# A change to a kernel

A Trainium2 kernel in Tile for eight cores. Each change is traced through the code before it is run; then its result is given, and at the end why.

## The inputs

From the reference program:

~~~python
D_MODEL = 1024
BATCH = 1
SEQ = 1024
DEPTH = 2
DEC_BATCH = 1
DEC_SEQ = 512
PAST_LEN = 128
N_META = 16
HEAD_DIM = 64
BLOCK = 128
WINDOW = 128
ROPE_THETA = 10000.0
EPS = 1e-6
NEG_INF = -1e30
A_WIDTH = D_MODEL // 2
A_HEADS = A_WIDTH // HEAD_DIM
A_KV_HEADS = A_HEADS // 4
A_GROUP = A_HEADS // A_KV_HEADS
B_WIDTH = D_MODEL - A_WIDTH
B_VDIM = 2 * HEAD_DIM
B_HEADS = B_WIDTH // B_VDIM
MIX_WIDTH = A_WIDTH + B_WIDTH
A_Q = A_HEADS * HEAD_DIM
A_KV = A_KV_HEADS * HEAD_DIM
B_QK = 2 * B_HEADS * HEAD_DIM
IN_SIZES = (A_Q, A_KV, A_KV, A_WIDTH, B_QK, B_QK, B_WIDTH, B_WIDTH)
IN_WIDTH = A_Q + 2 * A_KV + A_WIDTH + 2 * B_QK + 2 * B_WIDTH
kernel_name = 'hymba_style_window_gqa_diff_attn_encoder'
_drawn_inputs = setup_float32
def setup_float32(seed: int = 0) -> dict:
    key = jax.random.key(0)
    ks = jax.random.split(key, 14)
    f32 = jnp.float32
    return {
        'x_prompt': jax.random.normal(ks[0], (BATCH, SEQ, D_MODEL), f32),
        'x_sample': jax.random.normal(ks[1], (DEC_BATCH, DEC_SEQ, D_MODEL), f32),
        'meta_tokens': jax.random.normal(ks[2], (N_META, D_MODEL), f32),
        'w_in': jax.random.normal(ks[3], (DEPTH, D_MODEL, IN_WIDTH), f32) * D_MODEL ** -0.5,
        'w_out': jax.random.normal(ks[4], (DEPTH, MIX_WIDTH, D_MODEL), f32) * MIX_WIDTH ** -0.5,
        'pre_norm_g': 1.0 + 0.02 * jax.random.normal(ks[5], (DEPTH, D_MODEL), f32),
        'post_norm_g': 1.0 + 0.02 * jax.random.normal(ks[6], (DEPTH, D_MODEL), f32),
        'sink_logits': 0.5 * jax.random.normal(ks[7], (DEPTH, A_HEADS), f32),
        'lambda_q1': 0.1 * jax.random.normal(ks[8], (DEPTH, HEAD_DIM), f32),
        'lambda_k1': 0.1 * jax.random.normal(ks[9], (DEPTH, HEAD_DIM), f32),
        'lambda_q2': 0.1 * jax.random.normal(ks[10], (DEPTH, HEAD_DIM), f32),
        'lambda_k2': 0.1 * jax.random.normal(ks[11], (DEPTH, HEAD_DIM), f32),
        'subln_g': 1.0 + 0.02 * jax.random.normal(ks[12], (DEPTH, B_VDIM), f32),
    }
def setup_float32(seed=0):
    import zlib
    import numpy as np
    out = dict(_drawn_inputs(seed))
    spreads = {}
    factors = {}
    for name, (base, spread) in spreads.items():
        noise = np.random.default_rng([zlib.crc32(name.encode()), seed]).standard_normal(out[name].shape)
        drawn = base * np.exp(spread * noise) if base else spread * noise
        out[name] = __import__('jax').numpy.asarray(drawn.astype(out[name].dtype))
    for name, factor in factors.items():
        out[name] = (out[name] * factor).astype(out[name].dtype)
    return out
def setup_inputs():
    return {k: jnp.asarray(v).astype(jnp.bfloat16) for k, v in setup_float32(0).items()}
~~~

## The kernel

This version passes the check below. Parts that the changes do not touch are left out, as marked.

~~~python
import math
from contextlib import ExitStack
import numpy as np
import ml_dtypes
import concourse.bass as bass
from concourse import mybir
from concourse.libnrt import PhysicalAddress, get_dma_mask_from_physical, logical_to_physical_core_id
F32 = mybir.dt.float32
BF = mybir.dt.bfloat16
ALU = mybir.AluOpType
ACTF = mybir.ActivationFunctionType
AX = mybir.AxisListType
# ... lines 13 to 63 left out
def emit(tc, ins, outs, tabs, safe, flag):
    tab_d, cst_d, mm_d = tabs
    nc = tc.nc
    V, A, P, G = nc.vector, nc.scalar, nc.tensor, nc.gpsimd
# ... lines 68 to 75 left out
    with tc.sbuf_pool(name="const", bufs=1) as cp, \
# ... lines 77 to 84 left out
        def misc(name, dt=F32):
            return pp.tile([128, 512 if dt == F32 else 1024], dt, name=name, tag="misc", bufs=1)
        A.preload_act_table_set(LOADSETS)
        with tc.manual_schedule():
            ends = {}
            def open_gather():
                ends["P"] = wp.tile([128, 8, 1024], BF, name="ea", tag="w_aq")
                ends["S"] = wp.tile([64, 8, 1024], BF, name="eb", tag="w_ag") if safe else wp.tile([128, 4, 1024], BF, name="eb", tag="w_bk")
# ... lines 93 to 119 left out
            def count():
                okb = ap.tile([128, 8], BF, name="okb")
                V.tensor_copy(okb[:], oka[:, :, 0])
                pf = misc("pflag")
# ... lines 124 to 206 left out
            epst = cp.tile([128, 2], F32, name="epst")
            V.memset(epst[:, 0:1], EPS)
            V.memset(epst[:, 1:2], 1.0)
# ... lines 210 to 213 left out
            def vectors(r0, r1):
                pv = misc(f"pvec{r0}", BF)
# ... lines 216 to 239 left out
            PAs = {s: ap.tile([128, FS[s] // 16 if s == "P" else 4, 3, 128], BF, name=f"PA{s}") for s in "PS"}
# ... lines 241 to 246 left out
            for s, x, n in (("S", xb, 68), ("P", xa, 128)):
# ... lines 248 to 254 left out
                A.activation(sq[s][:], ptv, ACTF.Square)
                V.tensor_tensor(hT[s][:], ptv, g_b, ALU.mult)
                V.tensor_copy(xT[s][:], ptv)
            def rsqrt(out, in_, n, nparts=128, tmp=None):
                t = out if tmp is None else tmp
                A.activation(t, in_, ACTF.Ln, bias=epst[0:nparts, 0:1], scale=1.0 / n)
                A.activation(out, t, ACTF.Exp, scale=-0.5)
# ... lines 262 to 266 left out
            def small_vectors():
# ... lines 268 to 274 left out
                A.activation(lsum[:], lsum[:], ACTF.Exp)
# ... lines 276 to 279 left out
            rstd, cs, rtk, ys = {}, {}, {}, {}
            def layer(l, tail=None):
                if tail:
                    oP, g1, ogA, owner_diff0, owner_TB0 = tail
                def prenorm(s, l=l):
                    F = FS[s]
                    pss = misc(f"pss{s}{l}")
# ... lines 287 to 306 left out
                def rope(src, n, outf, s, name):
                    F = FS[s]
                    raw = dp.tile([128, 4, F], BF, name=name + "raw", tag="raw" + s)
                    A.activation(raw[:, 0:src.shape[1], :], src, ACTF.Copy)
# ... lines 311 to 321 left out
                if True:
# ... lines 323 to 329 left out
                    done = {}
                    def stage_kv(s):
                        t = proj(big(f"pkv{s}{l}")[:, 0, :], W["kv", l], 2 if s == "S" else 1, s)
                        F = FS[s]
                        def out_ak(t1, t2, raw):
                            akc = dp.tile([128, F], BF, name=f"akc{s}{l}", tag=f"akc{s}", bufs=1)
                            V.tensor_tensor(akc[:], t1[:, 0, :], t2[:, 0, :], ALU.add)
                            V.tensor_copy(sndk[s][0:64, 0:4, :], akc[0:64, :].unsqueeze(1).to_broadcast([64, 4, F]))
                            V.tensor_copy(sndk[s][0:64, 4:8, :], akc[64:128, :].unsqueeze(1).to_broadcast([64, 4, F]))
                            if s == "S":
                                avc = dp.tile([128, F], BF, name=f"avc{l}", tag="avc", bufs=1)
                                V.tensor_tensor(avc[:], raw[:, 1, :], rstd[s], ALU.mult)
                                V.tensor_copy(sav[:, 0:4, :], avc[0:64, :].unsqueeze(1).to_broadcast([64, 4, F]))
                                V.tensor_copy(sav[:, 4:8, :], avc[64:128, :].unsqueeze(1).to_broadcast([64, 4, F]))
                                a2a(rav[:], sav[:])
                        return rope(t, 1, out_ak, s, f"ak{s}{l}")
                    def stage_bk(s):
                        t = proj(big(f"pbk{s}{l}")[:, 0, :], W["bk", l], 4, s)
                        def out_bk(t1, t2, raw):
                            V.tensor_tensor(sndk[s][64:128, 0::2, :], t1[0:64], t2[0:64], ALU.add)
                            done["k", s] = V.tensor_tensor(sndk[s][64:128, 1::2, :], t1[64:128], t2[64:128], ALU.add)
                            a2a(K[s][:], sndk[s][:])
                        return rope(t, 4, out_bk, s, f"bk{s}{l}")
                    def stage_q(s, h):
                        nm = "aq" if h == 0 else "bq"
                        t = proj(big(f"pq{h}{s}{l}")[:, 0, :], W[nm, l], 4, s)
                        def out_q(t1, t2, raw):
                            for e in range(2):
                                r = slice(64 * e, 64 * e + 64)
                                done["q" + str(h), s] = V.tensor_tensor(sndq[s][64 * h:64 * h + 64, e::2, :], t1[r], t2[r], ALU.add)
                            r = slice(64 * h, 64 * h + 64)
                            a2a(Q["AB"[h], s][r], sndq[s][r])
                        return rope(t, 4, out_q, s, f"q{h}{s}{l}")
                    def stage_v(s):
                        t = big(f"pv{s}{l}")
                        F = FS[s]
                        if s == "S":
                            tv = proj(t[:, 0, :], W["bv", l], 4, s)
                        else:
                            for k in range(8):
                                P.matmul(t[:, 1, 0:128], hT[s][:, k, :], W["kv", l][:, k, 128:256], start=(k == 0), stop=(k == 7))
                            for k in range(8):
                                P.matmul(t[:, 0, :], hT[s][:, k, :], W["bv", l][:, k, :], start=(k == 0), stop=(k == 7))
                        def fin():
                            if s == "S":
                                V.tensor_tensor(sbv[:, 0::2, :], tv, rstd[s].unsqueeze(1).to_broadcast([128, 4, F]), ALU.mult)
                                done["v", s] = V.tensor_copy(sbv[:, 1::2, :], sbv[:, 0::2, :])
                                a2a(rbv[:], sbv[:])
                                return
                            sv = sndv[:].rearrange("p (a b) f -> p a b f", b=4)
                            avt = t[:, 1, 0:128].rearrange("p (a d) -> p a d", d=64).unsqueeze(2).to_broadcast([128, 2, 4, 64])
                            A.activation(sv[:, :, :, 129:193], avt, ACTF.Copy, scale=rtk[s])
                            bvt = t[:, 0, :].rearrange("p (a d) -> p a d", d=128)
                            A.activation(sndv[:, 0::2, 0:128], bvt, ACTF.Copy, scale=rtk[s])
                            done["v", s] = V.tensor_copy(sndv[:, 1::2, 0:128], sndv[:, 0::2, 0:128])
                            a2a(rvP[:], sndv[:])
                        return fin
                    gate = {}
                    def gate_mm(s, h, pool):
                        F = FS[s]
                        box = []
                        def piece(k0, n):
                            if not box:
                                box.append(pool(f"pg{h}{s}{l}"))
                                if h == 0:
                                    gate[s] = dp.tile([128, 8, F], BF, name=f"gate{s}{l}", tag=f"gate{s}", bufs=1)
                            w = W["ag" if h == 0 else "bg", l]
                            for k in range(k0, k0 + n):
                                for i in range(4):
                                    P.matmul(box[0][:, i * F:(i + 1) * F], w[:, k, 128 * i:128 * i + 128], hT[s][:, k, :],
                                             start=(k == 0 and i == 0), stop=(k == 7), skip_group_check=True)
                        n = 2 if s == "P" else 4
                        return [lambda k0=k0: piece(k0, n) for k0 in range(0, 8, n)], box
                    def gate_fin(s, h, box):
                        F = FS[s]
                        z = dp.tile([128, 4, F], BF, name=f"z{s}{l}{h}", tag="z" + s)
                        e = dp.tile([128, 4, F], F32, name=f"e{s}{l}{h}", tag="e" + s, bufs=2 if s == "S" else 1)
                        sg = dp.tile([128, 4, F], BF, name=f"sg{s}{l}{h}", tag="sg" + s)
                        def f0():
                            t = box[0][:, 0:4 * F].rearrange("p (i t) -> p i t", t=F)
# ... lines 410 to 419 stand in the diff
                            V.tensor_tensor(gate[s][:, 4 * h:4 * h + 4, :], sg[:], z[:], ALU.mult)
                        return [f0, f1, f2, f3]
                    def gate_steps(s, h, pool=misc):
                        mm, box = gate_mm(s, h, pool)
                        fin = []
                        def f(i):
                            if not fin:
                                fin.extend(gate_fin(s, h, box))
                            fin[i]()
                        return mm + [lambda i=i: f(i) for i in range(4)]
                    Kx = ap.tile([128, 640], BF, name=f"Kx{l}", tag="Kx")
                    rvx = ap.tile([128, 640], BF, name=f"rvx{l}", tag="rvx")
                    rax = ap.tile([64, 640], BF, name=f"rax{l}", tag="rax")
                    def unpack(dst, src, n):
                        V.tensor_copy(dst[:, 0:512].rearrange("p (r t) -> p r t", t=64), src[0:n, :, 0:64])
                        V.tensor_copy(dst[:, 512:640].rearrange("p (r t) -> p r t", t=16), src[0:n, :, 52:68])
                    def unpack_S():
                        unpack(Kx, K["S"], 128)
                        unpack(rax, rav, 64)
                        unpack(rvx, rbv, 128)
                    def operands_S():
                        for j0, n in ((0, 4), (4, 1)):
                            pt = acc(f"pvt{l}{j0}", BF)
                            ptv = pt[:].rearrange("p (c t) -> p c t", t=256)
                            for i in range(n):
                                c = slice(128 * (j0 + i), 128 * (j0 + i) + 128)
                                P.transpose(ptv[:, i, 0:128], rvx[:, c], ident)
                                P.transpose(ptv[:, i, 128:192], rax[:, c], ident[0:64, 0:64])
                            if j0 == 0:
                                A.activation(VBs[:, 0:4, 0:128], ptv[:, :, 0:128], ACTF.Copy)
                                V.tensor_copy(VAs[:, 0:4, 0:64], ptv[:, :, 128:192])
                            else:
                                for i in range(2):
                                    V.tensor_scalar(VBs[:, 4 + i, 0:128], ptv[:, 0, 0:128], vm[:, i:i + 1], None, ALU.mult)
                                    V.tensor_scalar(VAs[:, 4 + i, 0:64], ptv[:, 0, 128:192], vm[:, i:i + 1], None, ALU.mult)
                    NB = {"P": 8, "S": 4}
                    def ksrc(s, j):
                        if j == NB[s]:
                            return Kx[:, 512:640]
                        return K["P"][:, j, :] if s == "P" else Kx[:, 128 * j:128 * j + 128]
                    def vsrc(h, s, j):
                        t = VAs if h == "A" else VBs
                        if j == NB[s]:
                            return t[:, 4 + (s == "S"), :]
                        if s == "S":
                            return t[:, j, :]
                        return rvP[:, j, 129:194] if h == "A" else rvP[:, j, 0:129]
                    def qsrc(h, s, b0, b1):
                        q = Q[h, s]
                        return q[:, b0:b1, :] if s == "P" else q[:, 2 * b0:2 * b1, 0:64]
                    rls = RL[:, l, :]
                    so = {}
                    def put(s, half, dst0, dst1, src, rl, n):
                        d = src.shape[-1]
                        rlb = rl.unsqueeze(2).to_broadcast([128, n, d])
                        t = so[half, s]
                        def mul(o, a, b):
                            if half == "A":
                                return V.tensor_tensor(o, a, b, ALU.mult)
                            return V.scalar_tensor_tensor(o, a, mulB[0:a.shape[0], l:l + 1], b, ALU.mult, ALU.mult)
                        if s == "P":
                            m = mul(t[:, dst0:dst1, :], src, rlb)
                        else:
                            mul(t[:, 2 * dst0:2 * dst1:2, :], src[0:64], rlb[0:64])
                            m = V.scalar_tensor_tensor(t[:, 2 * dst0 + 1:2 * dst1:2, :], src[64:128], mulB[64:128, l:l + 1], rlb[64:128], ALU.mult, ALU.mult) \
                                if half == "B" else mul(t[:, 2 * dst0 + 1:2 * dst1:2, :], src[64:128], rlb[64:128])
                        done["o" + half, s] = m
                    def send_o(s, half):
                        dst = (ra if half == "A" else rb)[s]
                        return a2a(dst[0:128 if s == "P" else 64], so[half, s][:])
                    esq, MB = {}, {}
                    def masked(t, h, s, j):
                        nb = NB[s]
                        if h == "A" and j < nb:
                            b0, b1 = max(j - 1, 0), min(j + 2, nb)
                            d0 = b0 - (j - 1)
                            tw = t[:, 0, 0:384].rearrange("p (d t) -> p d t", t=128)
                            P.matmul(tw[:, 0::2, :], ident, masks, start=True, stop=False, skip_group_check=True)
                            P.matmul(tw[:, d0:d0 + b1 - b0, :], ksrc(s, j), qsrc("A", s, b0, b1), start=False, stop=True, skip_group_check=True)
                            return tw[:, d0:d0 + b1 - b0, :], b0, b1
# ... lines 500 to 507 left out
                    def maxima(h, s):
# ... lines 509 to 526 left out
                        if h == "A":
                            esq[s] = dp.tile([128, 8], F32, name=f"esq{s}{l}", tag="esq")
                            A.activation(esq[s][:, 0:nb], mb[:, 0:nb], ACTF.Exp, scale=-SC, bias=sinkf[:, l:l + 1])
# ... lines 530 to 532 left out
                    def steps_A(s):
                        nb = NB[s]
                        ro = 0 if s == "P" else 8
                        so["A", s] = dp.tile([128 if s == "P" else 64, 8, 64], BF, name=f"soA{s}{l}", tag=f"soA{s}", bufs=1)
# ... lines 537 to 548 left out
                        def scores(j0):
# ... lines 550 to 561 left out
                            A.activation(PA[:, j0:j0 + 2].rearrange("p j d t -> p j (d t)"), t[:, :, 0:384], ACTF.Exp, scale=SC)
# ... lines 563 to 566 left out
                        def scores_m():
# ... lines 568 to 575 left out
                            A.activation(PAm[:], t[:, 0:ng, :].rearrange("p a t -> p (a t)"), ACTF.Exp, scale=SC)
# ... lines 577 to 590 left out
                    def steps_B(s):
# ... lines 592 to 596 left out
                        def scores(j):
# ... lines 598 to 608 left out
                            A.activation(pb[:, 0:nb * 128], t[:, 0:nb // 4, :].rearrange("p a t -> p (a t)"), ACTF.Exp, scale=SC)
                            pbs[j] = pb
                        def outputs(j):
# ... lines 612 to 626 left out
                            if j == nb and s == "P":
                                rlm = dp.tile([128, 8], F32, name=f"rlm{l}", tag="rlm")
                                V.tensor_scalar(rlm[:], rls[:, ro:ro + 8], mulB[:, l:l + 1], None, ALU.mult)
                                for i in range(3):
                                    A.activation(so["B", s][:, 3 + i, :], accs[1][:, 129 * i:129 * i + 128], ACTF.Copy, scale=rlm[:, 3 + i:4 + i])
# ... lines 632 to 645 left out
                    def step_metas():
                        groups = []
                        esm = es if not safe else dp.tile([16, 4], F32, name="esm", tag="esm")
                        def safe_scores():
# ... lines 650 to 653 left out
                            for p in range(2):
                                ms = misc(f"ms{p}")
# ... lines 656 to 676 left out
                                if p == 0:
# ... lines 678 to 686 left out
                                    A.activation(esm[:], mbm[:], ACTF.Exp, scale=-SC, bias=sinkf[0:16, l:l + 1])
                            A.activation(PQ[:, 0:288], ms[:, 0:288], ACTF.Exp, scale=SC)
                        def scores():
                            if safe:
                                return safe_scores()
                            ms = misc("ms")
# ... lines 693 to 703 left out
                            A.activation(PQ[:, 0:288], ms[:, 0:288], ACTF.Exp, scale=SC)
# ... lines 705 to 751 left out
                    def owner_TA(s):
                        n = 128
                        og[s] = dp.tile([128, 8, FS[s]], BF, name=f"og{s}{l}", tag=f"og{s}", bufs=1)
                        pt = misc(f"pta{s}{l}", BF)
# ... lines 756 to 760 left out
                    def owner_TB(s):
                        n = 128
                        pt = misc(f"ptb{s}{l}", BF)
                        ptv = pt[:].rearrange("p (c t) -> p c t", t=128)
                        for c in range(4):
                            P.transpose(ptv[:, c, 0:n], ow[s][0:n, c, :], ident[0:n, 0:n])
                        return lambda: V.tensor_tensor(og[s][:, 4:8, 0:n], ptv[:, 0:4, 0:n], gate[s][:, 4:8, 0:n], ALU.mult)
                    def owner_T(s):
                        n = FS[s] if (l == 0 or s == "P") else 64
                        og[s] = dp.tile([128, 8, FS[s]], BF, name=f"og{s}{l}", tag=f"og{s}", bufs=1)
                        pt = misc(f"pt{s}{l}", BF)
# ... lines 772 to 780 left out
                    class Out:
# ... lines 782 to 793 left out
                        def half(self, b, k0):
                            F = self.F
                            if k0 == 0:
                                self.bank = misc(f"po{self.s}{self.l}{b}")[:, 0:4 * F].rearrange("p (c t) -> p c t", t=F)
# ... lines 798 to 803 left out
                        def square(self, b, t):
                            A.activation(self.sq[:, 4 * b:4 * b + 4, :], t, ACTF.Square)
# ... lines 806 to 816 left out
                        def total(self):
                            s, l, F = self.s, self.l, self.F
                            pso = misc(f"pso{s}{l}")
# ... lines 820 to 825 left out
                        def part(self, i):
# ... lines 827 to 834 left out
                            if l == 0:
                                A.activation(sq[s][:, c, :], x1[:, c, :], ACTF.Square)
                                V.tensor_tensor(hT[s][:, c, :], x1[:, c, :], vecb[:, 8 + c.start:8 + c.stop].unsqueeze(2).to_broadcast([128, 4, F]), ALU.mult)
                        def fin(self):
# ... lines 839 to 844 left out
                            for c in h:
                                V.tensor_tensor(x1[:, c, 0:F], self.pog[:, c, :], xo[:, c, 0:F], ALU.add)
                                A.activation(sq[s][:, c, :], x1[:, c, :], ACTF.Square)
# ... lines 848 to 850 left out
                    def to_tokens(dst, s, pool=acc):
                        n = 128 if s == "P" else 64
                        pt = pool("x1t" + s, BF)
                        for c in range(8):
                            P.transpose(pt[0:n, 128 * c:128 * c + 128], xT[s][:, c, 0:n], ident)
                        return lambda: V.tensor_copy(dst[:], pt[0:n, :])
                    def out1():
                        wo = W["out", 1]
                        ys["P"] = ap.tile([128, 1024], BF, name="yP")
                        t = [acc(f"py{h}") for h in range(2)]
                        def mms(h, k0):
                            for k in range(k0, k0 + 4):
                                P.matmul(t[h][:], og["P"][:, k, :], wo[:, k, 512 * h:512 * h + 512], start=(k == 0), stop=(k == 7))
                        mms(0, 0), mms(1, 0)
                        return lambda: out1b(t, mms)
                    def out1b(t, mms):
                        mms(0, 4)
                        mms(1, 4)
                        yss = dp.tile([128, 2], F32, name="yss", tag="yss")
                        jk = dp.tile([128, 1024], BF, name="jkP", tag="pb", bufs=3)
                        yn = dp.tile([128, 1024], BF, name="ynP", tag="yn", bufs=1)
                        for h in range(2):
                            A.activation(jk[:, 512 * h:512 * h + 512], t[h][:], ACTF.Square, accum_out=yss[:, h:h + 1])
                        V.tensor_tensor(yn[:, 0:512], t[0][:], pgb[:, 0:512], ALU.mult)
                        V.tensor_tensor(yss[:, 0:1], yss[:, 0:1], yss[:, 1:2], ALU.add)
                        rsqrt(yss[:, 0:1], yss[:, 0:1], 1024)
                        V.tensor_tensor(yn[:, 512:1024], t[1][:], pgb[:, 512:1024], ALU.mult)
                        def half(h):
                            c = slice(512 * h, 512 * h + 512)
                            V.scalar_tensor_tensor(ys["P"][:, c], yn[:, c], yss[:, 0:1], x1s["P"][:, c], ALU.mult, ALU.add)
                        return half
                    def run(items):
                        pend = []
                        for it in list(items) + [None] * 3:
                            new = [it() if it else None]
                            pend = [f for f in [g() for g in pend] + new if callable(f)]
                    def k_(f, *a):
                        return lambda: f(*a)
                    def with_loads(f, args, key, *loads):
                        def go():
                            g = f(*args)
                            def h():
                                r = g()
                                for nm in loads:
                                    for d in (load_wout(l) if nm == "out" else load_w(l, nm)):
                                        after(d, done[key])
                                return r
                            return h
                        return go
                    attn = steps_A("S") + steps_B("S")
                    if l == 0:
                        prenorm("S"), prenorm("P")
                        def opS():
                            operands_S()
                            A.activation(es[:], sinkt[:], ACTF.Exp)
                        last = []
                        def q1S():
                            unpack_S()
                            return stage_q("S", 1)
                        run([k_(stage_kv, "S"), k_(stage_kv, "P"), k_(stage_bk, "S"), k_(stage_bk, "P"),
                             k_(stage_q, "S", 0), k_(stage_q, "P", 0), with_loads(stage_v, ("S",), ("v", "S"), "ag"), k_(stage_v, "P"),
                             q1S, lambda: last.append(with_loads(stage_q, ("P", 1), ("q1", "P"), "bg", "out")()), small_vectors, opS])
                        def loads1():
                            for nm in ("kv", "bk", "aq", "bv"):
                                after(load_w(1, nm)[0], done["oA", "P"])
                        attn += step_metas() + steps_A("P") + steps_B("P")
                        extra, gp = {}, {}
                        def put_at(i, *fs):
                            for j, f in enumerate(fs):
                                extra.setdefault(i + j, []).append(f)
                        def at(k, f):
                            def go():
                                gp[k] = f()
                            return go
                        put_at(0, last[0])
                        put_at(5, *gate_steps("S", 0))
                        gP0 = gate_steps("P", 0)
                        put_at(0, *gP0[0:5])
                        put_at(12, *gate_steps("S", 1))
                        put_at(16, loads1)
                        dS = diff_steps("S")
                        put_at(14, *dS)
# ... lines 933 to 942 stand in the diff
                        g1 = gate_fin("P", 1, box)
                        ogA = owner_TA("P")
                        after(load_w(1, "bq")[0], done["oB", "P"])
                        stack.close()
                        opened.append(open_collective(1))
                        oP = Out("P")
                        return oP, g1, ogA, owner_diff, owner_TB
                    else:
                        g1[0]()
                        d = owner_diff0("P")
# ... lines 953 to 960 stand in the diff
                        fq0 = stage_q("S", 0)
                        g1[2]()
                        fbk()
                        oP.mm(0, 4)
                        g1[3]()
                        ogB = owner_TB0("P")
                        ogB()
                        fv = stage_v("S")
                        fq0()
                        oP.mm(4, 8)
                        after(load_w(1, "bg")[0], done["k", "S"])
                        fv()
                        oP.squares()
                        fq1 = stage_q("S", 1)
                        oP.scaled()
                        sg0, sg1 = gate_steps("S", 0, acc), gate_steps("S", 1, acc)
                        oP.total()
                        sg0[0](), sg0[1]()
                        oP.fin()
                        sg1[0](), sg1[1]()
                        fq1()
                        for d in load_wout(1):
                            after(d, done["q1", "S"])
                        prenorm("P")
                        fkv, fbk = stage_kv("P"), stage_bk("P")
                        unpack_S()
                        sg0[2](), sg1[2]()
                        fkv()
                        operands_S()
                        fbk()
                        sg0[3](), sg1[3](), sg0[4](), sg1[4]()
                        sg0[5](), sg1[5]()
                        x1s["P"] = ap.tile([128, 1024], BF, name="x1P", tag="xa")
                        attn += steps_A("P") + steps_B("P")
                        extra, gp = {}, {}
                        def put_at(i, *fs):
                            for j, f in enumerate(fs):
                                extra.setdefault(i + j, []).append(f)
                        def at(k, f):
                            def go():
                                gp[k] = f()
                            return go
                        put_at(0, at("q0", k_(stage_q, "P", 0)))
                        put_at(1, lambda: gp["q0"](), at("v", k_(stage_v, "P")))
                        put_at(2, lambda: gp["v"]())
                        extra[2].insert(0, at("q1", k_(stage_q, "P", 1)))
                        put_at(3, lambda: gp["q1"]())
                        gP0 = gate_steps("P", 0)
                        put_at(3, *gP0[0:5])
                        put_at(11, at("x", lambda: to_tokens(x1s["P"], "P", misc)), lambda: gp["x"]())
                        dS = diff_steps("S")
                        put_at(15, lambda: (dS[0](), dS[1]()), *dS[2:])
# ... lines 1013 to 1018 stand in the diff
                        eb, ea = ends["S"], ends["P"]
                        ogA = owner_TA("P")
# ... lines 1021 to 1046 stand in the diff
                            c = slice(512 * i, 512 * i + 512)
                            gather(cc, 2 * i, ys["P"][:, c], lambda r: ea[:, r, c], ea[:, :, c], outs[0][0].rearrange("(r p) d -> p r d", p=128)[:, :, c])
                        if not safe:
                            check(cc)
                            count()
            layer(1, layer(0))
            stack.close()
~~~

## The check

Each version is built for the chip and then run in the instruction-level simulator with its race detector on. The run must end, and the outputs must be finite and agree with the reference within bounds. A version can fail by a data race, a semaphore race, a deadlock, NaN or inf, wrong values, a read of memory that it has not written, or a refusal by the build. The simulator fills memory that was never written with NaN and refuses most reads of bytes that still belong to an earlier tile. Tile gives a tile its slot at its first write; tiles of one tag take their slots in the order in which the code first writes them, while other ready work may be reordered; a deadlock over slots is found when the kernel is built.

## Change 1, to the kernel above

~~~diff
--- before.py
+++ after.py
@@ -410,10 +410,10 @@
                             V.tensor_tensor(z[:], t, rstd[s].unsqueeze(1).to_broadcast([128, 4, F]), ALU.mult)
                             V.tensor_scalar(e[:], z[:], -40.0, None, ALU.max)
                             A.activation(e[:], e[:], ACTF.Exp, scale=-1.0)
+                        def f1():
+                            A.activation(e[:], e[:], ACTF.Ln, bias=epst[:, 1:2])
                             if h == 1:
                                 V.tensor_scalar(z[:], z[:], sublns[:, l:l + 1], None, ALU.mult)
-                        def f1():
-                            A.activation(e[:], e[:], ACTF.Ln, bias=epst[:, 1:2])
                         def f2():
                             A.activation(sg[:], e[:], ACTF.Exp, scale=-1.0)
                         def f3():
@@ -933,10 +933,9 @@
                         put_at(17, at("T", k_(owner_T, "S")), lambda: (gp["T"](), gp.update(o=Out("S").steps())))
                         for i, st in enumerate((18, 18, 19, 19, 20, 21, 22)):
                             put_at(st, lambda i=i: gp["o"][i]())
+                        put_at(18, *gP0[5:])
                         pipeline(attn, extra)
                         prenorm("S", 1)
-                        for f in gP0[5:]:
-                            f()
                         mm, box = gate_mm("P", 1, lambda nm: big(nm)[:, 0, :])
                         for f in mm:
                             f()
@@ -953,8 +952,8 @@
                         after(load_w(1, "ag")[0], ogA())
                         d[0]()
                         fkv = stage_kv("S")
+                        fbk = stage_bk("S")
                         d[1]()
-                        fbk = stage_bk("S")
                         d[2]()
                         g1[1]()
                         fkv()
@@ -1013,6 +1012,7 @@
                         put_at(18, at("T", k_(owner_T, "S")), lambda: (gp["T"](), gp.update(o=Out("S").steps())))
                         for i, st in enumerate((19, 19, 20, 20, 21)):
                             put_at(st, lambda i=i: gp["o"][i]())
+                        put_at(19, *gP0[5:])
                         pipeline(attn, extra)
                         stack.close()
                         cc = open_gather()
@@ -1021,26 +1021,27 @@
                         mm, box = gate_mm("P", 1, lambda nm: big(nm)[:, 0, :])
                         for f in mm:
                             f()
-                        for f in gP0[5:]:
-                            f()
                         ogA()
                         gp["o"][5](), gp["o"][6]()
                         g1 = gate_fin("P", 1, box)
                         g1[0]()
                         pyA = out1()
                         ys["S"] = ap.tile([64, 1024], BF, name="yS", tag="xb")
-                        tokS = to_tokens(ys["S"], "S", misc)
+                        tokS = to_tokens(ys["S"], "S")
                         d = owner_diff("P")
+                        d[0]()
                         g1[1]()
-                        d[0](), d[1]()
+                        d[1]()
+                        g1[2]()
+                        d[2]()
+                        g1[3]()
+                        ogB = owner_TB("P")
+                        ogB()
                         tokS()
-                        d[2]()
-                        g1[2](), g1[3]()
                         if safe:
                             gather(cc, 1, ys["S"][:], None, eb[:], outs[1][0].rearrange("(r p) d -> p r d", p=64))
                         else:
                             gather(cc, 1, ys["S"][:], lambda r: eb[64 * (r % 2):64 * (r % 2) + 64, r // 2, :], eb[:], outs[1][0].rearrange("(a q) d -> q a d", q=128))
-                        owner_TB("P")()
                         half = pyA()
                         for i in range(2):
                             half(i)
~~~

### Trace

**Step 1. The hunks.**
- Hunk 1: in `gate_fin`, the `h == 1` scaling of `z` by `sublns` moves from `f0` to `f1`, after the Ln. It touches `z` and `e` (tags `zS`/`zP`, `eS`/`eP`).
- Hunk 2: in layer 0, `gP0[5:]` moves from after the pipeline to `put_at(18, ...)`. It touches `e`, `sg`, `z`, `gate["P"][:, 0:4]`.
- Hunk 3: at layer 1 entry, `stage_bk("S")` is issued before `d[1]()`. It touches a `big` PSUM tile and tag `rawS`.
- Hunk 4: in layer 1, `gP0[5:]` goes to `put_at(19, ...)`.
- Hunk 5: the old `gP0[5:]` loop before `ogA()` goes; the `to_tokens` PSUM tile moves from `misc` to `acc`; `d`, `g1`, `owner_TB`, `tokS` are reordered.

**Step 2. Hunk 1: does anything read `z` between the two places?**
`f0` writes `z = t * rstd`, then `e = max(z, -40)`, then Exp on `e`. All of that comes before the scaling in both versions, so `e` comes from unscaled `z` either way. `f1` runs Ln on `e`, and now scales `z` in place. The next reader of `z` is `gate[...] = sg * z` in `f3`. Every caller runs `f1` before `f3`: `gate_steps` appends i = 0..3 in order; layer 1 entry runs `g1[0]`, `g1[1]`, `g1[2]`, `g1[3]`; the tail runs the same order. The closure keeps its own `l`, so layer 0's `g1` scales with `sublns[:, 0:1]` even when called from layer 1. The new neighbours are legal: a Vector `tensor_scalar` on SBUF with a [P,1] scalar, as before. The values are unchanged.

**Step 3. Hunk 2: which pieces are `gP0[5:]`, and do they run?**
For s = "P", n = 2, so `range(0, 8, 2)` gives four matmul pieces. With f0..f3 the list has 8 items. `gP0[0:5]` is four matmul pieces and f0, at steps 0..4. `gP0[5:]` is f1, f2, f3, now at 18, 19, 20. The earlier puts there reach index 22 (`(18, 18, 19, 19, 20, 21, 22)`), and those `Out` steps are needed for layer 0's result, so 18..20 are reached. `put_at` appends, so nothing is overwritten.

Could the order break? f0 creates `z`, `e`, `sg` at step 4. Tag `eP` has one slot; its next user is `gate_fin("P", 1, box)`, whose first write is in `g1[0]()` at layer 1 entry, after f2 read the first `e`. `gate["P"]` takes its slot at f3's first write, at step 20 with no earlier layer's tile in it. Readers of `gate["P"][:, 0:4]` are owner_TA's closure, called later. The f steps use no PSUM after f0, so the `misc` bank shared with `Out("S")` is not involved. This place holds.

**Step 4. Hunk 4: does index 21 exist in layer 1?**
f1, f2, f3 land on 19, 20, 21. If `pipeline` dropped 21, `gate["P"][:, 0:4]` would be unwritten when `ogA()` reads it. The body of `pipeline` is left out. The passing code places `gp["o"][4]` at 21 through `(19, 19, 20, 20, 21)`, while steps 5 and 6 are called by hand afterwards and need it, so 21 is a step that runs. The step-21 append comes after that entry in the same list. f3 therefore runs inside the pipeline, before `ogA()`.

The slot of `gate["P"]` (bufs=1) in layer 1 is taken at step 21. The former holder is layer 0's `gate["P"]`, last read by `owner_TB0("P")`'s closure `ogB()` at layer 1 entry, far earlier. `eP` in layer 1 is first written by f0 at step 7, also after layer 0's `g1[2]`. No cycle over slots.

**Step 5. Hunk 3: can two `big` tiles at once block?**
`fkv = stage_kv("S")` then `fbk = stage_bk("S")` each take a `big` tile. Before the change they were already both issued before `fkv()`; only `d[1]()` stood between. `owner_diff` and most of `rope` are left out. The printed part of `rope` copies the projection into `raw` with an Activation, which lets the PSUM go independently of `fkv`/`fbk`. `d[1]` now follows that copy on its engine; the copy needs only matmuls over `hT["S"]` and weights, and nothing there waits for `d[1]`. `fkv()` is still before `fbk()`, so the sends keep their order. Nothing printed closes a cycle.

**Step 6. Hunk 5: does the `acc` tile fit beside `py0` and `py1`?**
This is the dangerous access. `out1()` takes `acc("py0")` and `acc("py1")`, writes k = 0..3 of each, and holds both until `pyA()`, which now comes after `tokS`. The transposes into `acc("x1tS", BF)` sit on the TensorE queue ahead of `mms(0, 4)`. With two slots, they would wait for `py0`, whose release needs `mms(0, 4)` behind them: a deadlock.

How many slots has `acc`? Its definition is left out. `steps_B("P")` reads `accs[1][:, 129 * i:...]` for heads of blocks 3, 4, 5, so three 129-column blocks share a bank. Eight query blocks need `accs[0]`, `accs[1]`, `accs[2]`, and each accumulates over the keys j = 0..8, evacuated at `j == nb`. Those three are live together in the passing code, hence at least three slots. PSUM allows it: one `misc`, three `acc`, and two 2-bank `big` tiles are eight banks, the count the Trainium skill's PSUM page gives.

So `x1tS` takes the third slot, freed by the attention's evacuation, which was issued earlier. Whether `owner_diff` takes an `acc` tile is not printed; `diff` works on token-major received data and its transposes are in `owner_TB`, which uses `misc`.

The shape fits: `acc` with BF holds 4 × 256 = 1024 elements as `pvt` shows, and `to_tokens` writes eight runs of 128. Its bank differs from the `py` banks, so the open accumulation groups are not cleared.

**Step 7. Hunk 5: order of the rest.**
`xT["S"]` is complete after `gp["o"][6]()`, before the transposes. `owner_TB("P")` reads `ow["P"]` after `d[2]` and `gate["P"][:, 4:8]` after `g1[3]`; `ogB()` calls its closure before `pyA()`, so `mms(0, 4)` and `mms(1, 4)` find `og["P"][:, 4:8]` written. The `misc` tile `ptb` follows `pso` of `total` and `pta` of `owner_TA("P")`, whose readers are issued earlier. `tokS()` writes `ys["S"]` before the gather reads it. The gather itself, with its arguments, is unchanged.

**Step 8. Weighing.**
Every moved read still follows its writer. The riskiest new access is the `acc` tile for `x1tS` while `py0` and `py1` are open; the line that closes it is the `accs[1][:, 129 * i:129 * i + 128]` evacuation, which implies three live banks. The remaining risk is an `acc` user in the unprinted `owner_diff`, which would be a slot deadlock. The forecast is a pass.

Verdict before the run: it passes the check (chance of passing: 87 in 100).

### Result

The version passed the check.

## Why change 1 passed

A near version deadlocked:

~~~text
concourse.bass_interp.DeadlockException: Deadlock detected!
Tile ptbP1_2576 (needed by I-2577, InstMatmult from kernel.py::766) is waiting for a slot of tag 'misc' of pool 'ps' (bufs=1); all of that tag's slots are held by x1tS_2552.
If the tiles on a line above must be live at the same time, raise bufs= for their tag or give some of them another tag.
Core 0, ins I-2578, InstMatmult from kernel.py::766 deadlocked waiting for instruction I-2577, InstMatmult from kernel.py::766 to start in instruction I-2578
Core 0, ins I-2579, InstMatmult from kernel.py::766 deadlocked waiting for instruction I-2577, InstMatmult from kernel.py::766 to start in instruction I-2579
[cut]
~~~

From that version to this one:

~~~diff
--- before.py
+++ after.py
@@ -1028,5 +1028,5 @@
                         pyA = out1()
                         ys["S"] = ap.tile([64, 1024], BF, name="yS", tag="xb")
-                        tokS = to_tokens(ys["S"], "S", misc)
+                        tokS = to_tokens(ys["S"], "S")
                         d = owner_diff("P")
                         d[0]()
~~~

The place likeliest to break is the tail of layer 1. The change moves `ogB = owner_TB("P")` and `ogB()` ahead of `tokS()`. `to_tokens` transposes into its PSUM tile at the call, and only the returned `tokS()` copies it out. `owner_TB` takes `ptb` from `misc`, which is printed with `bufs=1`.

In the near version `x1tS` also came from `misc`. The message says `ptbP1_2576` waits for tag `misc`, "all of that tag's slots are held by x1tS_2552". The copy that frees `x1tS` is written after `ogB()`, whose product needs `ptb`. Both are Vector instructions written under `tc.manual_schedule()`, and the deadlock shows that their order stood: the copy waited behind a multiply that, through `ptb`, waited for it.

The line that keeps this version right is `tokS = to_tokens(ys["S"], "S")`, which falls to the default `pool=acc` and leaves `misc` free. In the passing kernel `x1tS` did sit in `misc`, but `tokS()` stood before `owner_TB("P")()`, so the slot was freed first.

The rule is slot lifetime under Tile: it comes from the code's `bufs=1` and the message. The near deadlock is found at build, so nothing reaches a chip; this version on a chip is not run.

The trace in hindsight. The forecast was right. Step 6 decided it: `x1tS` finds an `acc` slot beside `py0` and `py1`. The trace never asked what leaving `misc` buys; step 7 checks `ptb` only against `pso` and `pta`, not the former `x1tS`. Recounted: `gP0[5:]` is three items, at 18 to 20 and 19 to 21. Step 6's slot count and bank split, step 7's readers of `pso`, and steps 4 and 5 on `pipeline` and `owner_diff` rest on left-out lines. The pass settles that `acc` has a slot free there and that `owner_diff` closes no slot cycle.

To carry over. When a reorder under `tc.manual_schedule()` moves a tile's PSUM transposes, and the Vector instruction that reads them, ahead of the Vector copy that empties another tile, check whether the two tiles share a one-slot tag; if so, raise `bufs=`, give one of them another tag, or restore the old order.
